# A change to a kernel

A Trainium2 kernel in raw Bass. Each change is traced through the code before it is run; then its result is given, and at the end why.

## The inputs

From the reference program:

~~~python
D_MODEL = 1024
BATCH = 1
SEQ = 256
DEPTH = 1
DEC_BATCH = 8
DEC_SEQ = 4
PAST_LEN = 256
PAGE_SIZE = 128
HEAD_DIM = 64
DSA_GROUPS = ((128, 1), (512, 4), (2048, 16))
DSA_HEADS = 4
DSA_BLOCK = 128
MOBA_HEADS = 4
MOBA_BLOCK = 256
MOBA_TOPK = 3
MOBA_Q_CHUNK = 64
ROT_DIM = HEAD_DIM // 4
ROPE_THETA = 500000.0
D_FF = -(-8 * D_MODEL // (3 * 256)) * 256
N_DSA_GROUPS = len(DSA_GROUPS)
DSA_WIDTH = N_DSA_GROUPS * DSA_HEADS * HEAD_DIM
DSA_OUT = DSA_HEADS * HEAD_DIM
MOBA_WIDTH = MOBA_HEADS * HEAD_DIM
W_IN_SPLITS = [DSA_WIDTH, 2 * DSA_WIDTH, 3 * DSA_WIDTH, 3 * DSA_WIDTH + MOBA_WIDTH,
               3 * DSA_WIDTH + 2 * MOBA_WIDTH, 3 * DSA_WIDTH + 3 * MOBA_WIDTH,
               3 * DSA_WIDTH + 3 * MOBA_WIDTH + D_MODEL]
W_IN_COLS = 3 * DSA_WIDTH + 3 * MOBA_WIDTH + 2 * D_MODEL
LN_EPS = 1e-5
ALPHA = (2 * DEPTH) ** 0.25
BETA = (8 * DEPTH) ** -0.25
kernel_name = "dilated_moba_gated_deepnorm_decoder_step"
_drawn_inputs = setup_inputs
def setup_inputs(seed: int = 0) -> dict:
    key = jax.random.key(seed)
    ks = jax.random.split(key, 24)
    f32 = jnp.float32
    nrm = lambda k, shape, s: jax.random.normal(k, shape, f32) * s
    n_pages = PAST_LEN // PAGE_SIZE
    n_used = DEC_BATCH * n_pages
    n_phys = n_used + max(1, n_used // 4)
    page_table = jax.random.permutation(ks[0], n_phys)[:n_used].reshape(DEC_BATCH, n_pages).astype(jnp.int32)
    lw = [min(w, PAST_LEN) for w, _ in DSA_GROUPS]
    return {
        'x_prompt': nrm(ks[1], (BATCH, SEQ, D_MODEL), 1.0),
        'x_sample': nrm(ks[2], (DEC_BATCH, DEC_SEQ, D_MODEL), 1.0),
        'cache_kv_a0': nrm(ks[3], (DEPTH, DEC_BATCH, lw[0], 2, DSA_HEADS, HEAD_DIM), 1.0),
        'cache_kv_a1': nrm(ks[4], (DEPTH, DEC_BATCH, lw[1], 2, DSA_HEADS, HEAD_DIM), 1.0),
        'cache_kv_a2': nrm(ks[5], (DEPTH, DEC_BATCH, lw[2], 2, DSA_HEADS, HEAD_DIM), 1.0),
        'cache_kv_b': nrm(ks[6], (DEPTH, n_phys, PAGE_SIZE, 2, MOBA_HEADS, HEAD_DIM), 1.0),
        'page_table': page_table,
        'c_prompt': nrm(ks[7], (BATCH, D_MODEL), 1.0),
        'c_sample': nrm(ks[8], (DEC_BATCH, D_MODEL), 1.0),
        'w_ada': nrm(ks[9], (DEPTH, D_MODEL, 6 * D_MODEL), 0.5 * D_MODEL ** -0.5),
        'b_ada': nrm(ks[10], (DEPTH, 6 * D_MODEL), 0.02),
        'w_in': nrm(ks[11], (DEPTH, D_MODEL, W_IN_COLS), D_MODEL ** -0.5),
        'w_pa': nrm(ks[12], (DEPTH, DSA_OUT, D_MODEL), DSA_OUT ** -0.5),
        'w_pb': nrm(ks[13], (DEPTH, MOBA_WIDTH, D_MODEL), MOBA_WIDTH ** -0.5),
        'w_o': nrm(ks[14], (DEPTH, D_MODEL, D_MODEL), BETA * D_MODEL ** -0.5),
        'ln1_g': 1.0 + nrm(ks[15], (DEPTH, D_MODEL), 0.02),
        'ln1_b': nrm(ks[16], (DEPTH, D_MODEL), 0.02),
        'w_up': nrm(ks[17], (DEPTH, D_MODEL, 2 * D_FF), D_MODEL ** -0.5),
        'w_down': nrm(ks[18], (DEPTH, D_FF, D_MODEL), BETA * D_FF ** -0.5),
        'ln2_g': 1.0 + nrm(ks[19], (DEPTH, D_MODEL), 0.02),
        'ln2_b': nrm(ks[20], (DEPTH, D_MODEL), 0.02),
    }
def setup_inputs(seed=0):
    import zlib
    import numpy as np
    out = dict(_drawn_inputs(seed))
    spreads = {}
    factors = {'cache_kv_b': 6.395, 'ln1_g': 7.707, 'ln1_b': 7.771, 'ln2_g': 8.014, 'ln2_b': 8.339}
    for name, (base, spread) in spreads.items():
        noise = np.random.default_rng([zlib.crc32(name.encode()), seed]).standard_normal(out[name].shape)
        drawn = base * np.exp(spread * noise) if base else spread * noise
        out[name] = __import__('jax').numpy.asarray(drawn.astype(out[name].dtype))
    for name, factor in factors.items():
        out[name] = (out[name] * factor).astype(out[name].dtype)
    return out
~~~

## The kernel

This version passes the check below. Parts that the changes do not touch are left out, as marked.

~~~python
import math
from contextlib import ExitStack
import concourse.bass as bass
from concourse import mybir
from concourse.alu_op_type import AluOpType as ALU
F32 = mybir.dt.float32
F32R = mybir.dt.float32r
ACT = mybir.ActivationFunctionType
D = 1024
KT = D // 128
PROMPT = 256
DEC_B, DEC_T = 8, 4
SAMPLE = DEC_B * DEC_T
TOK = PROMPT + SAMPLE
# ... lines 15 to 17 left out
E = 64
ROT = E // 4
THETA = 500000.0
D_FF = -(-8 * D // (3 * 256)) * 256
FT = D_FF // 128
# ... lines 23 to 27 left out
SCALE = E ** -0.5
NEG = -1.0e30
RAW = 3
SPLIT = 4
# ... lines 32 to 37 left out
ADA2 = WO0 + 4
UP0 = ADA2 + 2
DOWN0 = UP0 + 22
# ... lines 41 to 67 left out
    b, _, t = row_of(np.arange(128))
# ... lines 69 to 83 left out
C_MS = 256 + 2 * TOK
# ... lines 85 to 88 left out
C_EPS = C_MB0 + 128
C_SELM = C_EPS + 1
C_SEL = C_SELM + 8
C_END = C_SEL + SAMPLE
# ... lines 93 to 119 left out
class Count:
    def __init__(self, sem):
        self.sem, self.n = sem, 0
    def up(self, ins):
        ins.then_inc(self.sem, 1)
        self.n = self.n + 1
# ... lines 126 to 136 left out
    return sum(len(heads) for _, _, heads in UNITS[:u])
def keys_of(u):
    br, t, _ = UNITS[u]
# ... lines 140 to 142 left out
def build(nc, x_prompt, x_sample, cache_a, cache_rows, cache_b, page_table, c_prompt, c_sample, w_ada, b_ada, w_in,
# ... lines 144 to 148 left out
    def sb(name, shape, dt=F32, offset=None):
        size = 4
        for n in shape[1:]:
            size *= n
        if offset is None:
            offset = at[0]
            at[0] += (size + 31) // 32 * 32
        return nc.alloc_sbuf_tensor_at(name, list(shape), dt, offset=offset), offset
    xT, _ = sb("xT", [128, KT, TOK])
    act_hi, _ = sb("act_hi", [128, KT, TOK], F32R)
    act_lo, _ = sb("act_lo", [128, KT, TOK], F32R)
    raw, _ = sb("raw", [128, RAW, 2048])
    w_hi, _ = sb("w_hi", [128, SPLIT, 1024], F32R)
    w_lo, _ = sb("w_lo", [128, SPLIT, 1024], F32R)
    cst, _ = sb("cst", [128, C_END])
    qkvg, o_qkvg = sb("qkvg", [128, 32, TOK])
    kvin, _ = sb("kvin", [128, 2, 6, 256])
# ... lines 166 to 169 left out
    o_tokens, _ = sb("o_tokens", [128, 2, 2, 256])
    mod, _ = sb("mod", [128, 48, 9])
    rowbuf, _ = sb("rowbuf", [18, 3, 256])
    mod_t, _ = sb("mod_t", [128, 8, 9])
    c_hl, _ = sb("c_hl", [128, KT, 18], F32R)
    small, _ = sb("small", [128, 128])
    rows, _ = sb("rows", [64, 128])
    pages, _ = sb("pages", [1, DEC_B * N_PAGES], mybir.dt.int32)
    x_tok, _ = sb("x_tok", [128, 3, D], F32, o_tok)
    s_msk, _ = sb("s_msk", [128, 832], F32, o_tmp)
    s_prb, _ = sb("s_prb", [128, 832], F32, o_tmp + 832 * 4)
    s_prbT, _ = sb("s_prbT", [128, 10, 128], F32, o_qz)
    msk, _ = sb("msk", [128, 768], F32, o_tmp)
    prb, _ = sb("prb", [128, 2, 768], F32, o_tmp + 768 * 4)
    prbT, _ = sb("prbT", [128, 2, 768], F32, o_tmp + 3 * 768 * 4)
    oT_hi, _ = sb("oT_hi", [128, 4, TOK], F32R, o_kT)
    oT_lo, _ = sb("oT_lo", [128, 4, TOK], F32R, o_qz)
    assert 4 * TOK <= 2 * 832 and 4 * TOK <= 4 * 2 * 4 * 48
    f_hi, _ = sb("f_hi", [128, FT, TOK], F32R, o_qkvg)
    f_lo, _ = sb("f_lo", [128, FT, TOK], F32R, o_qkvg + FT * TOK * 4)
    assert o_qkvg + 2 * FT * TOK * 4 <= o_tok
    ln_rows, _ = sb("ln_rows", [128, 2, D], F32, o_tok)
    y_tok, _ = sb("y_tok", [128, 3, D], F32, o_tok + 2 * D * 4)
    silu_t, _ = sb("silu_t", [128, 2, TOK], F32, o_tmp)
    f_t, _ = sb("f_t", [128, 2, TOK], F32, o_tmp + 2 * TOK * 4)
    rstd, _ = sb("rstd", [128, TOK], F32, o_tmp + 4 * TOK * 4)
    h_t, _ = sb("h_t", [128, 2, TOK], F32, o_tmp + 5 * TOK * 4)
    k_more, _ = sb("k_more", [128, 2, 6, 256], F32, o_tmp)
    v_more, _ = sb("v_more", [128, 6, 256], F32, o_kT)
    o_masked, _ = sb("o_masked", [128, 2, 512], F32, o_qkvg + 8 * TOK * 4)
    gated, _ = sb("gated", [128, 4, TOK], F32, o_tmp)
    shift, _ = sb("shift", [128, TOK], F32, o_tmp)
    off_mean, _ = sb("off_mean", [128, TOK], F32, o_tmp + TOK * 4)
    off_sq, _ = sb("off_sq", [128, TOK], F32, o_tmp + 2 * TOK * 4)
    h2_t, _ = sb("h2_t", [128, KT, TOK], F32, o_qkvg + 16 * TOK * 4)
    rope_t, _ = sb("rope_t", [128, 2, TOK], F32, o_tmp)
# ... lines 206 to 212 stand in the diff
    psum = nc.alloc_psum_tensor("psum", [128, 8, 512], F32)
    def sem(name):
        return nc.alloc_semaphore(name)
    const_in, x_in, c_in, rows_in, pages_in = sem("const_in"), sem("x_in"), sem("c_in"), sem("rows_in"), sem("pages_in")
    ln_rows_in = sem("ln_rows_in")
    raw_in = [sem(f"raw_in{i}") for i in range(RAW)]
    kv_in = [sem(f"kv_in{i}") for i in range(KV_PLACES)]
    tables_in, moved, masked_s, sel_done, ln1_ready = (sem(n) for n in ("tables_in", "moved", "masked_s", "sel_done", "ln1_ready"))
    stored, y_stored = sem("stored"), sem("y_stored")
    hi_ready, lo_ready, half_used = sem("hi_ready"), sem("lo_ready"), sem("half_used")
    acc_free = [sem("acc_free0"), sem("acc_free1")]
    turned_c, turned_rows, turned_x = sem("turned_c"), sem("turned_rows"), sem("turned_x")
    c_silu, c_hi, c_ready = sem("c_silu"), sem("c_hi"), sem("c_ready")
    x_ready_act, x_ready_dve = sem("x_ready_act"), sem("x_ready_dve")
    rows_ready = sem("rows_ready")
    ada_done, ada_row, ada_turned, ada_mod = sem("ada_done"), sem("ada_row"), sem("ada_turned"), sem("ada_mod")
    h_ready, h_hi, h_lo = sem("h_ready"), sem("h_hi"), sem("h_lo")
    evicted, sin_done, cos_done, roped = sem("evicted"), sem("sin_done"), sem("cos_done"), sem("roped")
    x_scaled = sem("x_scaled")
    qz_zero, qz_ready = sem("qz_zero"), sem("qz_ready")
    tok_turned, v_tok, k_tok = sem("tok_turned"), sem("v_tok"), sem("k_tok")
    kt_turned, kt_x, kt_y, scored_s = sem("kt_turned"), sem("kt_x"), sem("kt_y"), sem("scored_s")
    max_s, exp_s, prob_s = sem("max_s"), sem("exp_s"), sem("prob_s")
    probT_turned, probT_s, pv_s = sem("probT_turned"), sem("probT_s"), sem("pv_s")
    scored, maxed, exped, turned, prbT_a, prbT_b, pv_done, o_ready = (sem(n) for n in (
        "scored", "maxed", "exped", "turned", "prbT_a", "prbT_b", "pv_done", "o_ready"))
    oT_turned, oT_h, oT_l = sem("oT_turned"), sem("oT_h"), sem("oT_l")
    gate_ready = sem("gate_ready")
    pab_done, gated_ready, merged, merged_hi, merged_lo = (sem(n) for n in (
        "pab_done", "gated_ready", "merged", "merged_hi", "merged_lo"))
    z_ready, shift_done, shift_ready, shifted, squared = (sem(n) for n in (
# ... lines 244 to 253 stand in the diff
    def halves_of(n):
        if isinstance(n, int) and n >= DOWN0:
            c = n - DOWN0
            return 2 * DOWN0 + 11 * (c // 6) + 2 * (c % 6)
        return 2 * n
    def raw_need(n, slot):
# ... lines 260 to 283 left out
        place, _ = kv_place(b, kind)
# ... lines 285 to 289 left out
    def split_hi(act, nb, slot4, rslot, hh, need, by_rows=False):
        act.wait_ge(raw_in[rslot], need)
        if not isinstance(nb, int) or nb >= SPLIT:
            act.wait_ge(half_used, nb - SPLIT + 1)
        nc.scalar.activation(part(w_hi, slot4, by_rows), raw_half(rslot, hh, by_rows), ACT.Copy).then_inc(hi_ready, 1)
    def split_lo(dve, nb, slot4, rslot, hh, by_rows=False):
        dve.wait_ge(hi_ready, nb + 1)
        nc.vector.tensor_tensor(part(w_lo, slot4, by_rows), raw_half(rslot, hh, by_rows),
                                part(w_hi, slot4, by_rows).bitcast(F32), ALU.subtract).then_inc(lo_ready, 1)
    def halves(first, last):
        out = []
        for n in range(first, last):
            by_rows = PAB0 <= n < WO0 or n >= DOWN0
            for hh in range(1 if n >= DOWN0 and (n - DOWN0) % 6 == 5 else 2):
                nb = halves_of(n) + hh
                out.append((nb, nb % SPLIT, n % RAW, hh, by_rows, raw_need(n, n % RAW)))
        return out
    ALL = {h[0]: h for h in halves(0, DOWN0 + 12)}
    LAST = max(ALL)
    def hi_static(act, nb):
        if nb in ALL:
            _, s, r, hh, by, need = ALL[nb]
            split_hi(act, nb, s, r, hh, need, by)
    def lo_static(dve, nb):
        if nb in ALL:
# ... lines 315 to 320 stand in the diff
    def _(sp):
        sp.dma_start(cst[:, 0:C_COS], const[:, 0:C_COS]).then_inc(const_in, 16)
        sp.dma_start(ctok[0:1, :], c_prompt).then_inc(c_in, 16)
        sp.dma_start(ctok[1:9, :], c_sample).then_inc(c_in, 16)
        sp.dma_start(rows[0:48, :], b_ada.rearrange("a (j p) -> (a j) p", p=128)).then_inc(rows_in, 16)
        sp.dma_start(rows[48:56, :], ln1_g.rearrange("a (j p) -> (a j) p", p=128)).then_inc(rows_in, 16)
        sp.dma_start(rows[56:64, :], ln1_b.rearrange("a (j p) -> (a j) p", p=128)).then_inc(rows_in, 16)
        sp.dma_start(pages[:], page_table.rearrange("b n -> (b n)").unsqueeze(0)).then_inc(pages_in, 16)
        def load(n, slot, src, dst, first_use):
            if not first_use:
                sp.wait_ge(lo_ready, halves_of(n - RAW + 1))
            sp.dma_start(dst, src).then_inc(raw_in[slot], 16)
        for n in range(MIX0):
            load(n, n % RAW, w_ada_v[:, :, 256 * n:256 * n + 256], raw8(n % RAW), n < RAW)
            if n == 3:
                sp.dma_start(x_tok[:, 0:2, :], x_prompt.rearrange("a (t p) d -> p (a t) d", p=128)).then_inc(x_in, 16)
                sp.dma_start(x_tok[0:SAMPLE, 2, :], x_sample.rearrange("b t d -> (b t) d")).then_inc(x_in, 16)
        sp.dma_start(cst[:, C_COS:C_END], const[:, C_COS:C_END]).then_inc(tables_in, 16)
        with sp.Fori(0, MIX_TRIPS) as i:
            for k in range(6):
                col = sp.snap((i * 3 + (k // 2 if k % 2 == 0 else N_ADA0 + k // 2)) * 256)
                sp.wait_ge(lo_ready, i * 12 + 2 * (MIX0 + k - RAW + 1))
                sp.sem_inc(sp_past, 1)
                src = (w_in_v if k % 2 == 0 else w_ada_v)[:, :, bass.ds(col, 256)]
                sp.dma_start(raw8((MIX0 + k) % RAW), src).then_inc(raw_in[(MIX0 + k) % RAW], 16)
        def load_kv(b, kind):
            dst, s = kv_tile(b, kind), kv_in[kv_place(b, kind)[0]]
            sp.dma_start(dst[:, 0, :], cache_a[0][b, :, kind, :]).then_inc(s, 16)
            sp.dma_start(dst[:, 1:3, :], cache_a[1][b, :, kind, :].rearrange("(n p) c -> p n c", p=128)).then_inc(s, 16)
            src = cache_a[2][b, :, kind, :].rearrange("(g r) c -> g r c", r=16)[:, 0:4, :]
# ... lines 351 to 382 left out
        for b in range(2):
            sp.wait_ge(kt_turned, 2 * (4 + b) + 2)
            load_kv(b, 1)
        load_static(GATE0 + 5)
        sp.wait_ge(scored_s, 2 * DEC_B)
        load_kv(2, 1)
        load_static(GATE0 + 6)
        for b in range(3, DEC_B):
            sp.wait_ge(pv_s, b - 2)
# ... lines 392 to 395 left out
        with sp.Fori(0, UP_TRIPS) as i:
            for k in range(6):
                n = UP0 + k
                col = sp.snap((i * 3 + k // 2) * 256 + (D_FF if k % 2 == 0 else 0))
                sp.wait_ge(lo_ready, i * 12 + 2 * (n - RAW + 1))
                sp.sem_inc(sp_past, 1)
                sp.dma_start(raw8(n % RAW), w_up_v[:, :, bass.ds(col, 256)]).then_inc(raw_in[n % RAW], 16)
        for n in range(UP0 + 6 * UP_TRIPS, DOWN0):
# ... lines 404 to 406 left out
        for n in range(DOWN0, DOWN0 + 12):
            c, hcol = (n - DOWN0) % 6, (n - DOWN0) // 6
            nk = min(4, FT - 4 * c)
            dst = raw[:, n % RAW, 0:512 * nk].rearrange("p (k n) -> p k n", k=nk)
            load(n, n % RAW, w_down_v[:, 4 * c:4 * c + nk, 512 * hcol:512 * hcol + 512], dst, False)
# ... lines 412 to 417 stand in the diff
        sp.wait_ge(stored, 16 * N_POOL_STORES)
        sp.wait_ge(moved, 16 * 3 * DEC_B)
    def mm3(out, hi_l, lo_l, hi_r, lo_r, start, stop):
        nc.tensor.matmul(out, hi_l, hi_r, start=start, stop=False, skip_group_check=True)
        nc.tensor.matmul(out, hi_l, lo_r, start=False, stop=False, skip_group_check=True)
        return nc.tensor.matmul(out, lo_l, hi_r, start=False, stop=stop, skip_group_check=True)
    def unit_mm(pe, nb, slot, bank, rhs_ready=None, before=0):
        pe.wait_ge(lo_ready, nb + 1)
        wh, wl = part(w_hi, slot, False), part(w_lo, slot, False)
        for k in range(KT):
            if rhs_ready is not None:
                pe.wait_ge(rhs_ready, before + k + 1)
            mm = mm3(psum[:, bank, 0:TOK], wh[:, k, :], wl[:, k, :], act_hi[:, k, :], act_lo[:, k, :], k == 0, k == KT - 1)
        mm.then_inc(half_used, 1)
    def ada_mm(pe, nb, slot, bank, hh):
        pe.wait_ge(lo_ready, nb + 1)
        wh, wl = part(w_hi, slot, False), part(w_lo, slot, False)
        out = psum[0:18, bank, 128 * hh:128 * hh + 128]
        for k in range(KT):
            nc.tensor.matmul(out, c_hl[:, k, :], wh[:, k, :], start=(k == 0), stop=False, skip_group_check=True)
            mm = nc.tensor.matmul(out, c_hl[:, k, :], wl[:, k, :], start=False, stop=(k == KT - 1), skip_group_check=True)
        mm.then_inc(half_used, 1)
# ... lines 440 to 449 left out
    def _(pe):
# ... lines 451 to 576 left out
        def prompt_scores(u):
# ... lines 578 to 581 left out
            for i, h in enumerate(heads):
                p0, c0 = E * (h % 2), 512 * i
# ... lines 584 to 650 left out
        def ada_static(a, chunk, bank):
            for hh in range(2):
                nb = 2 * chunk + hh
                ada_mm(pe, nb, nb % SPLIT, bank, hh)
# ... lines 655 to 659 left out
        for h in range(4):
            nb = 2 * PAB0 + h
            pe.wait_ge(lo_ready, nb + 1)
# ... lines 663 to 666 left out
            wh, wl = w_hi[:, nb % SPLIT, :], w_lo[:, nb % SPLIT, :]
            for m in range(4):
# ... lines 669 to 673 left out
                for k in range(2):
                    c = 512 * k + 128 * m
                    mm = mm3(psum[:, PAB_BANK[m], 0:TOK], wh[:, c:c + 128], wl[:, c:c + 128],
                             oT_hi[:, 2 * (h % 2) + k, :], oT_lo[:, 2 * (h % 2) + k, :], k == 0, k == 1)
                mm.then_inc(half_used if m == 3 else pab_done, 1)
            if h == 0:
# ... lines 680 to 686 stand in the diff
            ones_mm(3, xT, m, n == 0, n == KT - 1)
            mm = ones_mm(6, qkvg[:, 8:16, :], m, n == 0, n == KT - 1)
            if n == KT - 1:
                mm.then_inc(sums_done, 1)
# ... lines 691 to 708 stand in the diff
        ada_turn(pe, 23, 5, 23 % 3)
        def up_pair(j, first=False):
            for q in range(4):
                nb = j * 4 + (2 * UP0 + q)
                if q < 2 and first:
                    pe.wait_ge(z_ready, KT)
                elif q < 2:
# ... lines 716 to 721 left out
        up_pair(0, True)
        up_pair(1)
        up_pair(2)
        with pe.Fori(1, UP_TRIPS) as i:
            for k in range(UP_PAIRS):
                up_pair(i * 3 + k)
# ... lines 728 to 764 stand in the diff
        nc.scalar.activation(c_t[:], psum[:, 0, 0:72].rearrange("p (k c) -> p k c", c=9), ACT.Silu).then_inc(c_silu, 1)
        act.wait_ge(c_silu, 1)
        nc.scalar.activation(c_hl[:, :, 0:9], c_t[:], ACT.Copy).then_inc(c_hi, 1)
        for nb in range(AHEAD):
            hi_static(act, nb)
        def ada_rows(a, bank, slot, used):
            act.wait_ge(half_used, used)
            nc.scalar.activation(rowbuf[:, slot, :], psum[0:18, bank, 0:256], ACT.Copy).then_inc(ada_row, 1)
        for a in range(N_ADA0):
            hi_static(act, 2 * a + AHEAD)
            ada_rows(a, 5 + a % 3, a % 3, 2 * a + 2)
            hi_static(act, 2 * a + 1 + AHEAD)
            if a == 5:
                for j in range(2):
                    act.wait_ge(turned_x, j + 1)
                    nc.scalar.activation(xT[:, 4 * j:4 * j + 4, 0:128], psum[:, 1 + j, :].rearrange("p (k c) -> p k c", c=128),
                                         ACT.Copy).then_inc(x_ready_act, 1)
        for k in range(KT):
            act.wait_ge(h_ready, k + 1)
            nc.scalar.activation(act_hi[:, k, :], qkvg[:, k, :], ACT.Copy).then_inc(h_hi, 1)
        def mix(i, kinds):
            for k in range(6):
                nb0 = i * 12 + 2 * (MIX0 + k)
                for hh in range(2):
                    nb = nb0 + hh
                    if k % 2 == 0 and kinds[k // 2]:
                        act.wait_ge(half_used, nb + 1)
# ... lines 792 to 796 left out
                    kk = k + 2
# ... lines 798 to 817 left out
        for br, (c0, c1) in enumerate(((0, 544), (544, 832))):
# ... lines 819 to 821 left out
        def softmax_exp(u):
# ... lines 823 to 826 left out
            for i in range(len(UNITS[u][2])):
                r, n = rows_before(u) + i, keys_of(u)
                act.wait_ge(maxed, r + 1)
                nc.scalar.activation(prb[:, u % 2, i * n:i * n + n], msk[:, i * n:i * n + n], ACT.Exp,
                                     bias=small[:, 16 + r:17 + r], scale=SCALE, accum_out=small[:, 32 + r:33 + r]).then_inc(exped, 1)
# ... lines 832 to 839 left out
        for s in range(16):
# ... lines 841 to 847 left out
            if s == 2:
                for n0, n1, rows_n, turned_n in ((0, 3, 128, 1), (3, 4, 64, 1), (4, 6, 128, 2), (6, 8, SAMPLE, 2), (8, 10, SAMPLE, 3)):
                    act.wait_ge(probT_turned, turned_n)
                    c0 = 128 * (n0 % 4)
                    src = psum[0:rows_n, 4 + n0 // 4, c0:c0 + 128 * (n1 - n0)].rearrange("p (k c) -> p k c", c=128)
                    ins = nc.scalar.activation(s_prbT[0:rows_n, n0:n1, :], src, ACT.Copy)
# ... lines 854 to 863 left out
        def oT_leading(br):
            act.wait_ge(oT_turned, br + 1)
            nc.scalar.activation(oT_hi[:, 2 * br:2 * br + 2, 0:PROMPT], psum[:, 3 - br, :].rearrange("p (k c) -> p k c", c=PROMPT),
                                 ACT.Copy).then_inc(oT_h, 1)
        oT_leading(0)
        act.wait_ge(sel_done, 1)
        nc.scalar.activation(oT_hi[:, :, PROMPT:TOK], psum[:, 7, 0:4 * SAMPLE].rearrange("p (k c) -> p k c", c=SAMPLE),
                             ACT.Copy).then_inc(oT_h, 1)
# ... lines 872 to 875 left out
        hi_static(act, 2 * ADA1 + AHEAD)
        sigmoids(12, 16)
        hi_static(act, 2 * ADA1 + 1 + AHEAD)
        sigmoids(16, 18)
        sigmoids(22, 24)
        hi_static(act, 2 * ADA1 + 2 + AHEAD)
        hi_static(act, 2 * ADA1 + 3 + AHEAD)
        ada_rows(21, 4, 21 % 3, 2 * ADA1 + 4)
        for h in range(4):
            hi_static(act, 2 * PAB0 + h + AHEAD)
            if h % 2 == 1:
                for m in range(2 * h - 2, 2 * h + 2):
                    act.wait_ge(merged, m + 1)
                    nc.scalar.activation(act_hi[:, m, :], qkvg[:, m, :], ACT.Copy).then_inc(merged_hi, 1)
        def square(m, ready, value):
            act.wait_ge(ready, value)
# ... lines 892 to 922 stand in the diff
        hi_static(act, 2 * ADA2 + 3 + AHEAD)
        def up_pair(j, k, i):
            for q in range(4):
                nb = j * 4 + (2 * UP0 + q)
                if q < 2:
                    act.wait_ge(half_used, nb + 1)
# ... lines 929 to 931 left out
                if isinstance(j, int):
                    hi_static(act, nb + AHEAD)
                else:
                    n2 = UP0 + 2 * k + 2 + q // 2
                    split_hi(act, nb + AHEAD, q, n2 % RAW, q % 2, (i * 2 + raw_need(n2, n2 % RAW) // 16) * 16)
                if q >= 2:
                    fi = j * 2 + (q - 2)
                    act.wait_ge(f_ready, fi + 1)
                    nc.scalar.activation(block_at(f_hi, fi), f_t[:, q - 2, :], ACT.Copy).then_inc(f_hi_ready, 1)
        for j in range(3):
            up_pair(j, j, 0)
            if j == 1:
                act.wait_ge(x1_scaled, 1)
                for m in range(KT):
                    nc.scalar.activation(xT[:, m, :], xT[:, m, :], ACT.Identity, bias=lnp[:, 72 + m:73 + m],
                                         scale=lnp[:, 64 + m:65 + m]).then_inc(x1_ready, 1)
        with act.Fori(1, UP_TRIPS) as i:
            for k in range(UP_PAIRS):
                up_pair(i * 3 + k, k, i)
        for j in range(UP_PAIRS * UP_TRIPS, PAIRS):
# ... lines 952 to 969 stand in the diff
        def link(ins):
            dve_link.up(ins)
            dve.wait_ge(dve_link.sem, dve_link.n)
        dve.wait_ge(c_hi, 1)
        V.tensor_tensor(c_hl[:, :, 9:18], c_t[:], c_hl[:, :, 0:9].bitcast(F32), ALU.subtract).then_inc(c_ready, 1)
        dve.wait_ge(turned_rows, 1)
        V.tensor_copy(lnp[:, 0:64], psum[:, 1, 0:64]).then_inc(rows_ready, 1)
        for nb in range(AHEAD):
            lo_static(dve, nb)
        dve.wait_ge(rows_ready, 1)
        V.tensor_scalar(lnp[:, 64:80], lnp[:, 48:64], ALPHA, None, ALU.mult).then_inc(ln1_ready, 1)
        def ada_add(a, bank):
            dve.wait_ge(ada_turned, a + 1)
            dst = mod[:, 2 * a:2 * a + 2, :] if isinstance(a, int) else mod[:, bass.ds(a * 2, 2), :]
            src = psum[:, bank, 256:292].rearrange("p (k h c) -> p k c h", k=2, h=2)
            V.tensor_reduce(dst, src, mybir.AxisListType.X, ALU.add).then_inc(ada_mod, 1)
        def add_bias(b0, b1, a_done):
            dve.wait_ge(ada_mod, a_done)
            link(V.tensor_tensor(mod[:, b0:b1, :], mod[:, b0:b1, :],
# ... lines 989 to 1061 left out
        gain, bias = (lnp[:, c:c + 8].unsqueeze(2).broadcast_to([128, 8, 9]) for c in (48, 56))
# ... lines 1063 to 1067 left out
        for g in range(4):
            for hp in range(2):
                for h2 in range(2):
                    dst = qz[E * h2:E * h2 + E, g, hp, :, :].rearrange("p q (s c) -> p q s c", c=16)
                    dst = dst[:, :, 0:3:2, 8 * hp + 4 * h2:8 * hp + 4 * h2 + 4]
                    src = qkvg[E * h2:E * h2 + E, q_blk(g, hp), PROMPT:TOK].rearrange("p (s q t) -> p q s t", s=2, t=4)
# ... lines 1074 to 1089 left out
        for j, (c0, c1, bank, o0) in enumerate(((0, 448, 2, 0), (448, 544, 3, 0), (544, 832, 3, 96))):
            ins = V.tensor_tensor_reduce(s_msk[:, c0:c1], psum[:, bank, o0:o0 + c1 - c0], cst[:, C_MS + c0:C_MS + c1],
# ... lines 1092 to 1096 left out
        def softmax_max(u):
# ... lines 1098 to 1104 left out
            for i in range(len(heads)):
                r = rows_before(u) + i
                src = psum[:, 2:4, :].rearrange("p b c -> p (b c)")[:, 512 * i:512 * i + n]
# ... lines 1108 to 1117 left out
        def out_copy(u):
# ... lines 1119 to 1123 left out
            for i, h in enumerate(heads):
                ins = V.tensor_scalar(o_tokens[:, t, br, E * h:E * h + E], psum[:, 6, E * i:E * i + E],
                                      small[:, 96 + r0 + i:97 + r0 + i], None, ALU.mult)
            ins.then_inc(o_ready, 1)
        def own_rows(half):
# ... lines 1129 to 1132 left out
            for br in range(2):
                ins = V.tensor_tensor(o_masked[:, half, 256 * br:256 * br + 256].rearrange("p (j e) -> p j e", e=E),
# ... lines 1135 to 1163 left out
        for nb in range(2 * ADA1, 2 * ADA1 + 4):
            lo_static(dve, nb + AHEAD)
        def merged_rest(m):
            dve.wait_ge(merged_hi, m + 1)
            V.tensor_tensor(act_lo[:, m, :], qkvg[:, m, :], act_hi[:, m, :].bitcast(F32), ALU.subtract).then_inc(merged_lo, 1)
        for h in range(4):
            dve.wait_ge(gate_ready, (1, 3, 3, 5)[h])
            for m in range(4):
# ... lines 1172 to 1174 left out
                else:
                    dve.wait_ge(half_used, 2 * PAB0 + h + 1)
# ... lines 1177 to 1180 left out
                V.tensor_tensor(dst, psum[:, PAB_BANK[m], 0:TOK], gate, ALU.mult).then_inc(gated_ready, 1)
            lo_static(dve, 2 * PAB0 + h + AHEAD)
            if h == 1:
                ada_add(21, 4)
# ... lines 1185 to 1187 left out
        def residual(m, bank, gi, done):
            g3 = mod[:, 8 * gi + m, 1:9].unsqueeze(2).broadcast_to([128, DEC_B, DEC_T])
            t3 = h_t[:, m % 2, 0:SAMPLE].rearrange("p (b t) -> p b t", t=DEC_T)
            p3 = psum[:, bank, PROMPT:TOK].rearrange("p (b t) -> p b t", t=DEC_T)
            link(V.tensor_tensor(t3, p3, g3, ALU.mult))
            link(V.tensor_tensor(xT[:, m, PROMPT:TOK], xT[:, m, PROMPT:TOK], h_t[:, m % 2, 0:SAMPLE], ALU.add))
            V.scalar_tensor_tensor(xT[:, m, 0:PROMPT], psum[:, bank, 0:PROMPT], mod[:, 8 * gi + m, 0:1], xT[:, m, 0:PROMPT],
                                   ALU.mult, ALU.add).then_inc(done, 1)
# ... lines 1196 to 1235 stand in the diff
        add_bias(40, 48, 24)
        def up_pair(j, k):
            for q in range(4):
                nb = j * 4 + (2 * UP0 + q)
                fi = j * 2 + (q - 2)
                if q >= 2:
                    dve.wait_ge(half_used, nb + 1)
                    dve.wait_ge(silu_ready, fi + 1)
                    if not isinstance(j, int) or j >= 1:
                        dve.wait_ge(f_lo_ready, fi - 1)
                    V.tensor_tensor(f_t[:, q - 2, :], psum[:, q % 2, 0:TOK], silu_t[:, q - 2, :], ALU.mult).then_inc(f_ready, 1)
                if isinstance(j, int):
                    lo_static(dve, nb + AHEAD)
                else:
                    split_lo(dve, nb + AHEAD, q, (UP0 + 2 * k + 2 + q // 2) % RAW, q % 2)
                if q >= 2:
                    dve.wait_ge(f_hi_ready, fi + 1)
                    V.tensor_tensor(block_at(f_lo, fi), f_t[:, q - 2, :], block_at(f_hi, fi).bitcast(F32), ALU.subtract).then_inc(f_lo_ready, 1)
# ... lines 1254 to 1260 left out
        dve.wait_ge(x1_ready, KT)
        def second(hcol):
            for m in range(4):
                if m < 3:
                    dve.wait_ge(down_done, 3 * hcol + m + 1)
                else:
                    dve.wait_ge(half_used, 2 * DOWN0 + 11 * hcol + 11)
                residual(4 * hcol + m, 4 * hcol + m, 5, z2_ready)
        for nb in range(2 * DOWN0, 2 * DOWN0 + 11):
            lo_static(dve, nb + AHEAD)
# ... lines 1271 to 1295 stand in the diff
        def cos_mult(blk, ru):
            pool.wait_ge(evicted, ru + 1)
            nc.gpsimd.tensor_tensor(block_at(qkvg, blk), block_at(qkvg, blk), cst[:, C_COS:C_COS + TOK], ALU.mult).then_inc(cos_done, 1)
        pool.wait_ge(tables_in, 16)
        with pool.Fori(0, 12) as i:
            cos_mult(i, i)
        for blk in range(18, 22):
            cos_mult(blk, blk - 6)
        nc.gpsimd.tensor_scalar(xT[:], xT[:], ALPHA, None, ALU.mult).then_inc(x_scaled, 1)
        pool.wait_ge(k_tok, 8)
        pool.wait_ge(v_tok, 8)
        for kind in range(2):
            for g in range(4):
                lo = PROMPT - (min(WIN[g], PROMPT) if g < 3 else PROMPT)
# ... lines 1310 to 1312 left out
        for kind in range(2):
            for g in range(4):
                dst = kv_sample[g][:, (BUF[g] - DEC_T if g < 3 else 0):, 256 * kind:256 * kind + 256]
                src = tok[0:SAMPLE, 2, kind, 256 * g:256 * g + 256]
                pool.dma_start(dst, src).then_inc(stored, 16)
        for m in range(KT):
# ... lines 1319 to 1326 stand in the diff
            pool_step_count.up(ins)
            pool.wait_ge(pool_step, pool_step_count.n)
        pool_step_count = Count(pool_step)
        xs, hs = xT[:, :, PROMPT:TOK], h2_t[:, :, PROMPT:TOK]
        xs4, hs4 = (v.rearrange("p k (b t) -> p k b t", t=DEC_T) for v in (xs, hs))
# ... lines 1332 to 1342 stand in the diff
        pool.dma_start(ln_rows[:, 0, :], ln2_g.broadcast_to([128, D])).then_inc(ln_rows_in, 16)
        pool.dma_start(ln_rows[:, 1, :], ln2_b.broadcast_to([128, D])).then_inc(ln_rows_in, 16)
        with pool.Fori(0, DEC_B) as b:
            pool.wait_ge(half_used, b * 5 + 2 * UP0)
# ... lines 1347 to 1352 stand in the diff
_OUTS = [(1, PROMPT, D), (DEC_B, DEC_T, D)] + \
        [(1, 1, min(w, PROMPT), 2, 4, E) for w in WIN] + [(1, 1, PROMPT, 2, 4, E)] + \
        [(1, DEC_B, b, 2, 4, E) for b in BUF] + [(1, DEC_B, DEC_T, 2, 4, E)]
def kernel(**inputs):
    import numpy as np
    import concourse.bacc as bacc
# ... lines 1359 to 1380 left out
~~~

## The check

Each version is built for the chip and then run in the instruction-level simulator with its race detector on. The run must end, and the outputs must be finite and agree with the reference within bounds. A version can fail by a data race, a semaphore race, a deadlock, NaN or inf, wrong values, a read of memory that it has not written, or a refusal by the build. The simulator fills memory that was never written with NaN and refuses most reads of bytes that still belong to an earlier tile.

## Change 1, to the kernel above

~~~diff
--- before.py
+++ after.py
@@ -206,7 +206,7 @@
     ctok, _ = sb("ctok", [9, D], F32, o_tmp)
     c_t, _ = sb("c_t", [128, KT, 9], F32, o_tmp + 8 * TOK * 4)
     lnp, _ = sb("lnp", [128, 80])
-    st6, _ = sb("st6", [128, 3, 2, 6])
+    st6, _ = sb("st6", [128, 3, 4, 6])
     ident = cst[:, C_ID:C_ID + 128]
     ones = cst[:, C_ONE:C_ONE + 128]
     assert at[0] <= nc.sbuf_usable_end
@@ -244,10 +244,12 @@
         "z_ready", "shift_done", "shift_ready", "shifted", "squared"))
     sums_done, off_ready, var_ready, std_ready, rstd_ready = (sem(n) for n in (
         "sums_done", "off_ready", "var_ready", "std_ready", "rstd_ready"))
+    centred = sem("centred")
     centred_s, h2s_ready, pool_step, x1_scaled = (sem(n) for n in ("centred_s", "h2s_ready", "pool_step", "x1_scaled"))
     x1_ready, h2_ready, h2_hi, h2_lo = (sem(n) for n in ("x1_ready", "h2_ready", "h2_hi", "h2_lo"))
     silu_ready, f_ready, f_hi_ready, f_lo_ready = sem("silu_ready"), sem("f_ready"), sem("f_hi_ready"), sem("f_lo_ready")
     down_done, z2_ready, z2_turned = sem("down_done"), sem("z2_ready"), sem("z2_turned")
+    z2_kept, y_gained, y_done_pool = sem("z2_kept"), sem("y_gained"), sem("y_done_pool")
     var2, std2, rs2, y_norm, y_done = sem("var2"), sem("std2"), sem("rs2"), sem("y_norm"), sem("y_done")
     dve_link = Count(sem("dve_link"))
     sp_past, pe_past, dve_past = sem("sp_past"), sem("pe_past"), sem("dve_past")
@@ -315,6 +317,10 @@
             _, s, r, hh, by, need = ALL[nb]
             split_lo(dve, nb, s, r, hh, by)
     PAB_BANK = (0, 1, 6, 3)
+    SHIFT_BLOCKS = 2
+    SHIFT_ORDER = (4, 5, 6, 7, 0, 1, 2, 3)
+    SUM_ORDER = (4, 0, 1, 2, 3, 5, 6, 7)
+    SUMS_AFTER = {5: (0, 1), 6: (2, 3, 4), 7: (5,)}
     AHEAD = SPLIT
     block = ctx.enter_context(nc.Block())
     @block.sync
@@ -412,6 +418,8 @@
         for t in range(3):
             rows_n = 128 if t < 2 else SAMPLE
             sp.wait_ge(y_done, t + 1)
+            if t < 2:
+                sp.wait_ge(y_done_pool, t + 1)
             dst = y_prompt[0, 128 * t:128 * t + 128, :] if t < 2 else y_sample.rearrange("b t d -> (b t) d")
             sp.dma_start(dst, y_tok[0:rows_n, t, :]).then_inc(y_stored, 16)
         sp.wait_ge(y_stored, 16 * 3)
@@ -680,7 +688,6 @@
                 ada_turn(pe, 21, 4, 21 % 3)
         def ones_mm(bank, src, m, first, last):
             return nc.tensor.matmul(psum[:, bank, 0:TOK], ones, src[:, m, :], start=first, stop=last)
-        SUM_ORDER = (5, 6, 0, 1, 2, 3, 4, 7)
         def sums(n):
             m = SUM_ORDER[n]
             pe.wait_ge(squared, n + 1)
@@ -691,18 +698,17 @@
         for m in range(KT):
             pe.wait_ge(*((gated_ready, 13 + m) if m < 2 else (z_ready, m - 1)))
             unit_mm(pe, 2 * WO0 + m, (2 * WO0 + m) % SPLIT, m % 2, merged_lo if m == 0 else None)
-            if 1 <= m <= 4:
-                pe.wait_ge(z_ready, m)
-                mm = ones_mm(2, xT, m - 1, m == 1, m == 4)
-                if m == 4:
-                    mm.then_inc(shift_done, 1)
-            if m == 7:
-                sums(0)
-        for n in range(1, 6):
-            sums(n)
-        ada_static(22, ADA2, 7)
-        for n in range(6, KT):
-            sums(n)
+            if m == SHIFT_BLOCKS:
+                for k in range(SHIFT_BLOCKS):
+                    pe.wait_ge(z_ready, k + 1)
+                    mm = ones_mm(2, xT, k, k == 0, k == SHIFT_BLOCKS - 1)
+                mm.then_inc(shift_done, 1)
+            for n in SUMS_AFTER.get(m, ()):
+                sums(n)
+        sums(6)
+        ada_mm(pe, 2 * ADA2, (2 * ADA2) % SPLIT, 7, 0)
+        sums(7)
+        ada_mm(pe, 2 * ADA2 + 1, (2 * ADA2 + 1) % SPLIT, 7, 1)
         pe.wait_ge(ada_mod, 22)
         ada_static(23, ADA2 + 1, 5)
         ada_turn(pe, 22, 7, 22 % 3)
@@ -728,37 +734,45 @@
         for j in range(UP_PAIRS * UP_TRIPS, PAIRS):
             up_pair(j)
         def z2_turn(m):
-            pe.wait_ge(z2_ready, 4 * (m // 4 + 1))
+            if m == 4:
+                pe.wait_ge(z2_kept, 3)
+            pe.wait_ge(z2_ready, max(m + 1, 4))
             for t in range(3):
                 nt = 128 if t < 2 else SAMPLE
-                mm = nc.tensor.transpose(psum[0:nt, t + 3 * (m // 4), 128 * (m % 4):128 * (m % 4) + 128],
-                                         xT[:, m, 128 * t:128 * t + nt], ident)
-            mm.then_inc(z2_turned, 1)
+                nc.tensor.transpose(psum[0:nt, t, 128 * (m % 4):128 * (m % 4) + 128],
+                                    xT[:, m, 128 * t:128 * t + nt], ident).then_inc(z2_turned, 1)
+        def down_mm(hcol, kk, m):
+            nb = 2 * DOWN0 + 11 * hcol + kk // 2
+            wh, wl = w_hi[:, nb % SPLIT, :], w_lo[:, nb % SPLIT, :]
+            for k in range(2):
+                c = 512 * k + 128 * m
+                mm = mm3(psum[:, 4 * hcol + m, 0:TOK], wh[:, c:c + 128], wl[:, c:c + 128],
+                         f_hi[:, kk + k, :], f_lo[:, kk + k, :], kk + k == 0, kk + k == FT - 1)
+            if m == 3:
+                mm.then_inc(half_used, 1)
+            elif kk == FT - 2:
+                mm.then_inc(down_done, 1)
         for hcol in range(2):
-            for kk in range(0, FT, 2):
-                nb = 2 * DOWN0 + 11 * hcol + kk // 2
-                pe.wait_ge(lo_ready, nb + 1)
-                wh, wl = w_hi[:, nb % SPLIT, :], w_lo[:, nb % SPLIT, :]
+            for kk in range(0, FT if hcol == 0 else FT - 6, 2):
+                pe.wait_ge(lo_ready, 2 * DOWN0 + 11 * hcol + kk // 2 + 1)
                 if hcol == 0:
-                    pe.wait_ge(f_lo_ready, kk // 2 + 1)
+                    pe.wait_ge(f_lo_ready, kk + 2)
                 if hcol == 0 and kk == 0:
                     pe.wait_ge(f_ready, 2 * PAIRS)
                 if hcol == 1 and kk == 0:
                     pe.wait_ge(ada_mod, 24)
                 for m in range(4):
-                    for k in range(2):
-                        c = 512 * k + 128 * m
-                        mm = mm3(psum[:, 4 * hcol + m, 0:TOK], wh[:, c:c + 128], wl[:, c:c + 128],
-                                 f_hi[:, kk + k, :], f_lo[:, kk + k, :], kk + k == 0, kk + k == FT - 1)
-                    if m == 3:
-                        mm.then_inc(half_used, 1)
-                    elif kk == FT - 2:
-                        mm.then_inc(down_done, 1)
+                    down_mm(hcol, kk, m)
                 if hcol == 1 and kk == 4:
                     for m in range(4):
                         z2_turn(m)
-        for m in range(4, 8):
-            z2_turn(m)
+        pe.wait_ge(lo_ready, 2 * DOWN0 + 22)
+        for m in range(4):
+            for kk in range(FT - 6, FT, 2):
+                down_mm(1, kk, m)
+            if m >= 1:
+                z2_turn(4 + m - 1)
+        z2_turn(7)
     @block.scalar
     def _(act):
         act.wait_ge(turned_c, 1)
@@ -892,31 +906,34 @@
             nc.scalar.activation(qkvg[:, 8 + m, :], xT[:, m, :], ACT.Square).then_inc(squared, 1)
         for m in range(KT):
             hi_static(act, 2 * WO0 + m + AHEAD)
+            if m == SHIFT_BLOCKS:
+                act.wait_ge(shift_done, 1)
+                nc.scalar.activation(shift[:], psum[:, 2, 0:TOK], ACT.Copy, scale=float(KT // SHIFT_BLOCKS)).then_inc(shift_ready, 1)
             if m == 4:
-                act.wait_ge(shift_done, 1)
-                nc.scalar.activation(shift[:], psum[:, 2, 0:TOK], ACT.Copy, scale=2.0).then_inc(shift_ready, 1)
-            if m == 6:
+                square(4, z_ready, 5)
+                square(0, shifted, 5)
+            if m == 5:
+                square(1, shifted, 6)
+                square(2, shifted, 7)
+                square(3, shifted, 8)
                 square(5, z_ready, 6)
-            if m == 7:
-                square(6, z_ready, 7)
-        for m in range(5):
-            square(m, shifted, 4 + m)
-        square(7, z_ready, 8)
-        ada_rows(22, 7, 22 % 3, 2 * ADA2 + 2)
+            if m >= 6:
+                square(m, z_ready, m + 1)
+        hi_static(act, 2 * ADA2 + AHEAD)
         nc.scalar.activation(small[:, 70:71], cst[:, C_EPS:C_EPS + 1], ACT.Sqrt)
         act.wait_ge(sums_done, 1)
         nc.scalar.activation(off_mean[:], psum[:, 3, 0:TOK], ACT.Copy).then_inc(off_ready, 1)
         nc.scalar.activation(off_sq[:], psum[:, 3, 0:TOK], ACT.Square).then_inc(off_ready, 1)
         act.wait_ge(var_ready, 1)
         nc.scalar.activation(rstd[:], off_sq[:], ACT.Sqrt, bias=cst[:, C_EPS:C_EPS + 1]).then_inc(std_ready, 1)
-        hi_static(act, 2 * ADA2 + AHEAD)
         hi_static(act, 2 * ADA2 + 1 + AHEAD)
+        ada_rows(22, 7, 22 % 3, 2 * ADA2 + 2)
         ada_rows(23, 5, 23 % 3, 2 * ADA2 + 4)
         for m in range(KT):
             act.wait_ge(h2_ready, m + 1)
             nc.scalar.activation(act_hi[:, m, 0:PROMPT], h2_t[:, m, 0:PROMPT], ACT.Identity,
                                  bias=mod[:, 24 + m, 0:1]).then_inc(h2_hi, 1)
-            if m == 1:
+            if m == 2:
                 act.wait_ge(h2s_ready, 1)
                 nc.scalar.activation(act_hi[:, :, PROMPT:TOK], h2_t[:, :, PROMPT:TOK], ACT.Copy).then_inc(h2_hi, 1)
         hi_static(act, 2 * ADA2 + 2 + AHEAD)
@@ -952,18 +969,21 @@
             up_pair(j, 0, 0)
         for nb in range(2 * DOWN0, LAST + 1):
             hi_static(act, nb + AHEAD)
+        act.wait_ge(ln_rows_in, 32)
+        for t in range(3):
+            nt = 128 if t < 2 else SAMPLE
+            act.wait_ge(z2_turned, 10 + t)
+            nc.scalar.activation(y_tok[0:nt, t, 0:512], psum[0:nt, t, :], ACT.Copy).then_inc(z2_kept, 1)
+        nc.scalar.activation(small[:, 70:71], cst[:, C_EPS:C_EPS + 1], ACT.Sqrt)
         for t in range(3):
             nt = 128 if t < 2 else SAMPLE
             act.wait_ge(var2, t + 1)
             nc.scalar.activation(small[0:nt, 60 + t:61 + t], small[0:nt, 51 + 2 * t:52 + 2 * t], ACT.Sqrt,
                                  bias=cst[0:nt, C_EPS:C_EPS + 1]).then_inc(std2, 1)
-        act.wait_ge(ln_rows_in, 32)
-        for t in range(3):
-            nt = 128 if t < 2 else SAMPLE
-            act.wait_ge(rs2, t + 1)
-            for hcol in range(2):
-                nc.scalar.activation(y_tok[0:nt, t, 512 * hcol:512 * hcol + 512], psum[0:nt, t + 3 * hcol, :], ACT.Identity,
-                                     bias=small[0:nt, 66 + t:67 + t], scale=small[0:nt, 63 + t:64 + t]).then_inc(y_norm, 1)
+            if t < 2:
+                act.wait_ge(rs2, t + 1)
+                nc.scalar.activation(y_tok[:, t, 0:512], y_tok[:, t, 0:512], ACT.Identity,
+                                     bias=small[:, 66 + t:67 + t], scale=small[:, 63 + t:64 + t]).then_inc(y_norm, 1)
     @block.vector
     def _(dve):
         V = nc.vector
@@ -1196,40 +1216,40 @@
         dve.wait_ge(x_scaled, 1)
         for m in range(KT):
             dve.wait_ge(half_used, 2 * WO0 + m + 1)
-            if m >= 5:
-                dve.wait_ge(shifted, m - 4)
+            if m >= 4:
+                dve.wait_ge(shifted, m - 3)
             residual(m, m % 2, 2, z_ready)
             lo_static(dve, 2 * WO0 + m + AHEAD)
-        ada_add(22, 7)
+        lo_static(dve, 2 * ADA2 + AHEAD)
         dve.wait_ge(off_ready, 2)
         V.tensor_tensor(off_sq[:], psum[:, 6, 0:TOK], off_sq[:], ALU.subtract).then_inc(var_ready, 1)
-        for j in range(2):
-            x4 = xT[:, 4 * j:4 * j + 4, 0:PROMPT]
-            ins = V.tensor_tensor(x4, x4, off_mean[:, 0:PROMPT].unsqueeze(1).broadcast_to([128, 4, PROMPT]), ALU.subtract)
-            if j == 0:
-                link(ins)
-        dve_link.up(ins)
+        x4 = xT[:, 0:4, 0:PROMPT]
+        dve_link.up(V.tensor_tensor(x4, x4, off_mean[:, 0:PROMPT].unsqueeze(1).broadcast_to([128, 4, PROMPT]), ALU.subtract))
         dve.wait_ge(std_ready, 1)
         V.reciprocal(rstd[:], rstd[:]).then_inc(rstd_ready, 1)
         dve.wait_ge(rstd_ready, 1)
         dve.wait_ge(dve_link.sem, dve_link.n)
         def h2_rest(m):
-            dve.wait_ge(h2_hi, m + 1 if m < 2 else m + 2)
+            dve.wait_ge(h2_hi, m + 1 if m < 3 else m + 2)
             V.scalar_tensor_tensor(act_lo[:, m, 0:PROMPT], h2_t[:, m, 0:PROMPT], mod[:, 24 + m, 0:1], act_hi[:, m, 0:PROMPT].bitcast(F32),
                                    ALU.add, ALU.subtract).then_inc(h2_lo, 1)
         for m in range(KT + 1):
+            if m in (4, 6):
+                dve.wait_ge(centred, m // 2 - 1)
             if m < KT:
                 V.scalar_tensor_tensor(h2_t[:, m, 0:PROMPT], xT[:, m, 0:PROMPT], mod[:, 32 + m, 0:1], rstd[:, 0:PROMPT],
                                        ALU.mult, ALU.mult).then_inc(h2_ready, 1)
-            if m == 2:
-                dve.wait_ge(h2_hi, 3)
+            if m == 3:
+                dve.wait_ge(h2_hi, 4)
                 V.tensor_tensor(act_lo[:, :, PROMPT:TOK], h2_t[:, :, PROMPT:TOK], act_hi[:, :, PROMPT:TOK].bitcast(F32),
                                 ALU.subtract).then_inc(h2_lo, 1)
                 h2_rest(0)
-            if m >= 2:
+                h2_rest(1)
+            if m >= 3:
                 h2_rest(m - 1)
-            if m == 3 or m == 5:
-                lo_static(dve, 2 * ADA2 + AHEAD + (m - 3) // 2)
+            if m == 4:
+                lo_static(dve, 2 * ADA2 + 1 + AHEAD)
+        ada_add(22, 7)
         ada_add(23, 5)
         lo_static(dve, 2 * ADA2 + 2 + AHEAD)
         lo_static(dve, 2 * ADA2 + 3 + AHEAD)
@@ -1271,25 +1291,47 @@
         second(0)
         for nb in range(2 * DOWN0 + 11, LAST + 1):
             lo_static(dve, nb + AHEAD)
+        def piece(t, q):
+            nt = 128 if t < 2 else SAMPLE
+            src = y_tok[0:nt, t, 256 * q:256 * q + 256] if q < 2 else psum[0:nt, t, 256 * (q - 2):256 * (q - 2) + 256]
+            dve_link.up(V.bn_stats(st6[0:nt, t, q, :], src))
+        for t in range(3):
+            dve.wait_ge(z2_kept, t + 1)
+            piece(t, 0)
+            piece(t, 1)
         second(1)
-        dve.wait_ge(z2_turned, 8)
         for t in range(3):
             nt = 128 if t < 2 else SAMPLE
-            for hcol in range(2):
-                link(V.bn_stats(st6[0:nt, t, hcol, :], psum[0:nt, t + 3 * hcol, :]))
+            dve.wait_ge(z2_turned, 3 * 7 + t + 1)
+            piece(t, 2)
+            piece(t, 3)
+            dve.wait_ge(dve_link.sem, dve_link.n)
             V.bn_aggr(small[0:nt, 50 + 2 * t:52 + 2 * t], st6[0:nt, t, :, :].rearrange("p a b -> p (a b)")).then_inc(var2, 1)
+        dve.wait_ge(ln_rows_in, 32)
+        dve.wait_ge(var2, 3)
+        def gained(t, c0, c1, src):
+            nt = 128 if t < 2 else SAMPLE
+            dve_link.up(V.scalar_tensor_tensor(y_tok[0:nt, t, c0:c1], src, small[0:nt, 50 + 2 * t:51 + 2 * t],
+                                               ln_rows[0:nt, 0, c0:c1], ALU.subtract, ALU.mult))
+        def biased(t, c0, c1):
+            nt = 128 if t < 2 else SAMPLE
+            dve.wait_ge(dve_link.sem, dve_link.n)
+            V.scalar_tensor_tensor(y_tok[0:nt, t, c0:c1], y_tok[0:nt, t, c0:c1], small[0:nt, 63 + t:64 + t],
+                                   ln_rows[0:nt, 1, c0:c1], ALU.mult, ALU.add).then_inc(y_done, 1)
         for t in range(3):
             nt = 128 if t < 2 else SAMPLE
             dve.wait_ge(std2, t + 1)
             link(V.reciprocal(small[0:nt, 63 + t:64 + t], small[0:nt, 60 + t:61 + t]))
             V.scalar_tensor_tensor(small[0:nt, 66 + t:67 + t], small[0:nt, 50 + 2 * t:51 + 2 * t], -1.0, small[0:nt, 63 + t:64 + t],
                                    ALU.mult, ALU.mult).then_inc(rs2, 1)
-        dve.wait_ge(ln_rows_in, 32)
         for t in range(3):
             nt = 128 if t < 2 else SAMPLE
-            dve.wait_ge(y_norm, 2 * t + 2)
-            link(V.tensor_tensor(y_tok[0:nt, t, :], y_tok[0:nt, t, :], ln_rows[0:nt, 0, :], ALU.mult))
-            V.tensor_tensor(y_tok[0:nt, t, :], y_tok[0:nt, t, :], ln_rows[0:nt, 1, :], ALU.add).then_inc(y_done, 1)
+            gained(t, 512, D, psum[0:nt, t, :])
+            if t == 2:
+                gained(t, 0, 512, y_tok[0:nt, t, 0:512])
+                biased(t, 0, D)
+            else:
+                biased(t, 512, D)
     @block.gpsimd
     def _(pool):
         nc.gpsimd.memset(qz[:], 0.0).then_inc(qz_zero, 1)
@@ -1319,8 +1361,8 @@
             pool.wait_ge(gated_ready, 8 * (m // 4) + 4 + m % 4 + 1)
             nc.gpsimd.tensor_tensor(qkvg[:, m, :], qkvg[:, m, :], gated[:, m % 4, :], ALU.add).then_inc(merged, 1)
         pool.wait_ge(shift_ready, 1)
-        for m in (5, 6, 7, 0, 1, 2, 3, 4):
-            if m < 5:
+        for m in SHIFT_ORDER:
+            if m < 4:
                 pool.wait_ge(z_ready, m + 1)
             nc.gpsimd.tensor_tensor(xT[:, m, :], xT[:, m, :], shift[:], ALU.subtract).then_inc(shifted, 1)
         def step(ins):
@@ -1332,11 +1374,19 @@
         by_token = lambda v: v[:, PROMPT:TOK].unsqueeze(1).broadcast_to([128, KT, SAMPLE])
         by_batch = lambda i: mod[:, 8 * i:8 * i + 8, 1:9].unsqueeze(3).broadcast_to([128, KT, DEC_B, DEC_T])
         pool.wait_ge(off_ready, 1)
-        step(nc.gpsimd.tensor_tensor(xs, xs, by_token(off_mean), ALU.subtract))
+        nc.gpsimd.tensor_tensor(xs, xs, by_token(off_mean), ALU.subtract).then_inc(centred_s, 1)
+        def centre(m):
+            x2 = xT[:, m:m + 2, 0:PROMPT]
+            nc.gpsimd.tensor_tensor(x2, x2, off_mean[:, 0:PROMPT].unsqueeze(1).broadcast_to([128, 2, PROMPT]),
+                                    ALU.subtract).then_inc(centred, 1)
+        centre(4)
+        pool.wait_ge(centred_s, 1)
         pool.wait_ge(rstd_ready, 1)
         step(nc.gpsimd.tensor_tensor(hs, xs, by_token(rstd), ALU.mult))
         step(nc.gpsimd.tensor_tensor(hs4, hs4, by_batch(4), ALU.mult))
         nc.gpsimd.tensor_tensor(hs4, hs4, by_batch(3), ALU.add).then_inc(h2s_ready, 1)
+        centre(6)
+        pool.wait_ge(centred, 2)
         pool.wait_ge(h2_ready, KT)
         nc.gpsimd.tensor_tensor(xT[:], xT[:], rstd[:].unsqueeze(1).broadcast_to([128, KT, TOK]), ALU.mult).then_inc(x1_scaled, 1)
         pool.wait_ge(stored, 16 * N_POOL_STORES)
@@ -1347,6 +1397,13 @@
             for g in range(3):
                 pool.dma_start(kv_sample[g][bass.ds(b, 1), 0:BUF[g] - DEC_T, :],
                                cache_rows[g][bass.ds(b, 1), DEC_T:BUF[g], :]).then_inc(moved, 16)
+        pool.wait_ge(ln_rows_in, 32)
+        for t in range(2):
+            y = y_tok[:, t, 0:512]
+            pool.wait_ge(y_norm, t + 1)
+            nc.gpsimd.tensor_tensor(y, y, ln_rows[:, 0, 0:512], ALU.mult).then_inc(y_gained, 1)
+            pool.wait_ge(y_gained, t + 1)
+            nc.gpsimd.tensor_tensor(y, y, ln_rows[:, 1, 0:512], ALU.add).then_inc(y_done_pool, 1)
     ctx.close()
 _INS = ["x_prompt", "x_sample", "cache_kv_a0", "cache_kv_a1", "cache_kv_a2", "cache_kv_b", "page_table", "c_prompt", "c_sample",
         "w_ada", "b_ada", "w_in", "w_pa", "w_pb", "w_o", "ln1_g", "ln1_b", "w_up", "w_down", "ln2_g", "ln2_b"]
~~~

### Trace

1. Hunks in order.
   - `st6` grows to four pieces per tile.
   - New semaphores: `centred`, `z2_kept`, `y_gained`, `y_done_pool`.
   - New constants: `SHIFT_BLOCKS`, `SHIFT_ORDER`, `SUMS_AFTER`; `SUM_ORDER` moves there with new values.
   - SP also waits on `y_done_pool` before two stores.
   - PE: shift sum over 2 blocks (bank 2); sums (banks 3, 6) start earlier; `ada_mm` halves (bank 7) interleave with them.
   - PE tail: transposes all go to banks 0 to 2, one increment each; the last three weight halves run m-major.
   - ACT: reordered squares, `shift` scale 4, `y_tok` low half copied out, partial normalisation.
   - DVE: shifted waits, centring of blocks 0 to 3 only, h2 one stage deeper, `ada_add(22)` later, new final norm.
   - Pool: new shift order, `centre(4)`, `centre(6)`, tail on `y_tok`.

2. `st6`: 144 bytes become 288, padded 160 to 288, so +128 bytes. The total cannot be formed from the printed lines. `bn_aggr` sees 4*6 = 24 values of four equal 256-element pieces, which matches D = 1024.

3. Shift. Does PE read xT 0 and 1 before Pool alters them? At m = 2, PE waits `z_ready` 1 and 2, sums into bank 2, then increments `shift_done`. ACT writes `shift` after it, and Pool starts at `shift_ready`. The scale KT//2 = 4 replaces 2.0 for half as many blocks. `shift` shares bytes with `gated[:, 0]`; `unit_mm` for m = 0 has waited `merged_lo` up to 8, so every merge has read `gated`.

4. Order against residuals. Pool does 4,5,6,7,0,1,2,3. DVE at m = 4 waits `shifted` 1 and at m = 7 waits `shifted` 4, so blocks 4 to 7 are shifted before their residual. Blocks 0 to 3 wait `z_ready` m+1 and give counts 5 to 8. Squares go 4 (`z_ready` 5), 0 (`shifted` 5), 1, 2, 3 (6, 7, 8), 5, 6, 7, exactly `SUM_ORDER`. `sums(n)` waits `squared` n+1, so the mapping holds.

5. Can this ring stall? ACT m = 2 needs `half_used` 2*WO0+3 and `z_ready` 2, both available. ACT m = 5: hi of 2*WO0+9 needs `half_used` 2*WO0+6, which is unit 5, issued before `sums(0)`. PE after m = 6 needs `squared` 5, and ACT made it at m = 5. PE after m = 7 needs `squared` 6, i.e. `z_ready` 6; unit 5 and `shifted` 2 supply it. `sums(7)` needs `squared` 8: ACT m = 7 needs `half_used` 2*WO0+8, and DVE residual 7 needs unit 7. DVE m = 6 waits for hi 2*WO0+10, which needs only unit 6 and ACT's squares through 5. No cycle.

6. Halves of ADA2. `ada_mm(2*ADA2)` = 2*WO0+8 needs the lo made at DVE m = 4. Its `half_used` frees hi 2*ADA2+4, and DVE does that lo before `off_ready`. Half +5 is split by ACT after `var_ready` and by DVE at m = 4 of h2, so nb order is kept. Bank 7 takes two completed groups in disjoint columns; the second start clears only bits, and the Trainium skill's PSUM page says data stays. Banks 3 and 6 keep their open groups untouched. Their PAB contents were read by DVE before `z_ready` 5, on which `squared` 1 rests.

7. Moved `ada_add(22)`. The h2 loop reads mod blocks 24 to 39; this add writes 44 and 45, used after `add_bias(40, 48, 24)`. ACT's `ada_rows(23)` needs `half_used` 2*ADA2+4, whose lo's (2*WO0+10, +11) are finished. The body of `ada_turn` is left out, but the h2 loop needs nothing from PE after those halves.

8. Centring. DVE subtracts in blocks 0 to 3 of the prompt, Pool in 4 and 5, then 6 and 7; sample columns are separate bytes. DVE waits `centred` 1 at m = 4 and 2 at m = 6. Pool reaches `centre(6)` after `h2s_ready`, needing `rstd_ready`, already given. At m = 3 DVE waits `h2_hi` 4: ACT m = 2 plus the sample copy, needing `h2_ready` 3 and `h2s_ready`. Does m-1 map correctly? Blocks 0 to 2 have counts 1 to 3, sample 4, block 3 count 5 = m+2. `h2_lo` still has the sample first, then blocks in order.

9. Does `silu_t` overwrite `off_mean` while `centre(6)` reads it? They share bytes. Block 6's h2 waits `centred` 2, and the first up results need act_hi/act_lo of that block; PE's h2 wait stands in left-out lines. Pool's final multiply waits `centred` 2 and `h2_ready` 8, so every DVE read of xT has ended; `centred_s` covers the sample part that formerly had `step`.

10. Down weights. FT = 22, so hcol 1 runs kk = 0..14 as eight halves, then waits `lo_ready` 2*DOWN0+22. Half 2*DOWN0+21 needs `half_used` 2*DOWN0+18; the loop supplied 19. Three halves occupy distinct slots out of four. For m < 3 `down_done` comes at kk = 20; m = 3 increments `half_used` thrice to 2*DOWN0+22, the value `second(1)` waits for. The `f_lo_ready` wait kk+2 tops at 22 = 2*PAIRS, reachable before DVE enters `second(0)`.

11. Transposes. After m = 3, tile t, the count is 9+t+1 = 10+t; ACT waits that. After m = 7 it is 22+t; DVE waits 3*7+t+1. The Trainium skill's TensorE page states matmuls complete in program order, so these counts name their banks. `z2_turn(4)` overwrites banks 0 to 2 after `z2_kept` 3, whose sole readers were ACT's copies. It follows m = 1 of the tail and waits `z2_ready` 5: residual 4 needs `down_done` 4, given. Meanwhile residuals read banks 4 to 7, one behind PE's write bank. Does DVE's wait for `z2_kept` before `second(1)` deadlock? All lo's are issued earlier and ACT needs only turns 10 to 12 and `ln_rows_in`. It does not.

12. `y_tok` reuse of the old token area: ACT waits `ln_rows_in` 32, and Pool issues those loads after `stored`. Hence the earlier write is ordered.

13. Final norm. Pieces 0 and 1 read `y_tok` after `z2_kept`; `bn_aggr` waits the full `dve_link`. ACT rewrites `y_tok` low half only after `rs2` t+1, later than those reads. DVE handles 512:D: (x-mean)*gain, then *rstd+bias, with a link wait between; for t = 2 it handles all columns. Pool multiplies and adds after `y_norm` t+1 and `y_gained`. SP waits for both writers. Only one PSUM input per DVE instruction, and Pool touches SBUF alone. ACT alternates `std2` and `rs2` with DVE without a cycle.

14. Weighing. No fault follows from the printed lines. The riskiest new access is PE's overwrite of banks 0 to 2 by `z2_turn(4)`, closed by `pe.wait_ge(z2_kept, 3)`; next is `centre(6)` on `off_mean`, closed by `dve.wait_ge(centred, m // 2 - 1)`. Remaining doubt is the unprinted helpers and the space total. The forecast is a pass.

Verdict before the run: it passes the check (chance of passing: 88 in 100).

### Result

The version passed the check.

## Why change 1 passed

A near version failed with a data race:

~~~text
RaceCondition: Single-core race (core 0)
WRITE(y_tok_82) without proper synchronization with prior op READ(tok_60) that updates stored to 16, but this WRITE only waited on stored >= 0. The prior op is SDMA packets on SWDGE queue 0 (qPoolDynamic) engines 0,1,2,3,4,5,6,7,8,9,10,11,12,13,14,15 (#0 on engine 0).
Prior Instruction I-7398 :  PL DMACopy wait:S[v_tok]>=8 out=[dt.float32@out_2_set:[[512, 128], [1, 256]]] in=[dt.float32@tok_60_set+2048:[[6144, 128], [1, 256]]] queue=qPoolDynamic mode=Copy oob_is_err=True cce_op=AluOpType.bypass single_packet=False ant_dge_precooked=False  update:S[stored]+=16
[cut]
~~~

From that version to this one:

~~~diff
--- before.py
+++ after.py
@@ -970,4 +970,5 @@
         for nb in range(2 * DOWN0, LAST + 1):
             hi_static(act, nb + AHEAD)
+        act.wait_ge(ln_rows_in, 32)
         for t in range(3):
             nt = 128 if t < 2 else SAMPLE
~~~

The easiest place to break is the new early copy on the scalar engine:

`nc.scalar.activation(y_tok[0:nt, t, 0:512], psum[0:nt, t, :], ACT.Copy).then_inc(z2_kept, 1)`

`y_tok` starts `2 * D * 4` bytes into the area at `o_tok`. The near version's message names `WRITE(y_tok_82)` against a Pool-queue DMA reading `tok_60_set+2048`, 256 columns per partition. Taken in elements, that offset equals `2 * D`, the start of `y_tok`. The write had waited only on `stored >= 0`, and nothing else printed orders it after that read.

The sole difference is `act.wait_ge(ln_rows_in, 32)` before the copies. Pool executes `pool.wait_ge(stored, 16 * N_POOL_STORES)` and only then issues the two loads that raise `ln_rows_in` by 16 each. The value 32 therefore implies that the stores counted by `stored` have finished reading `tok`. Before the change the same wait stood ahead of the first `y_tok` activation; the change moved the write earlier and the wait with it.

The deciding rule, from the message and the code: a compute engine's write over aliased bytes must be ordered, here by a wait chain, after the completion of the earlier DMA read. The Trainium skill's DMA page adds that the full completion count is what shows a DMA done. The chip was not run.

The trace in hindsight. The forecast was right. Step 12 decided it: it follows `ln_rows_in` 32 back through Pool's loads to `stored`, the chain whose absence gave the near version its race. It says only "the earlier write is ordered" and does not name the hazard, the store DMAs' reads of `tok`; step 14 ranks other accesses as riskier. The recounts hold: `st6` +128 bytes, `half_used` 19 against 18, transpose counts 10+t and 22+t, `h2_hi` 4. Step 9 rested partly on PE's left-out h2 wait, and steps 2 and 7 met left-out parts; the build, with its `assert at[0] <= nc.sbuf_usable_end`, settles the space total of step 2, and the pass settles the others for the simulator only.

To carry over. When a change adds an earlier write to a buffer that shares bytes with the source of outgoing DMAs, check that the writing engine itself waits, directly or through a chain, for those DMAs' full completion count before its first write.
